# A change to a kernel

A Trainium2 kernel in Tile. Each change is traced through the code before it is run; then its result is given, and at the end why.

## The inputs

From the reference program:

~~~python
D_MODEL = 1024
BATCH = 1
SEQ = 1024
DEPTH = 1
MIX_WIDTH = D_MODEL
CONV_WIDTH = MIX_WIDTH // 2
FFT_WIDTH = MIX_WIDTH - CONV_WIDTH
GROUP_DIM = 64
CONV_HEADS = CONV_WIDTH // GROUP_DIM
FFT_GROUPS = FFT_WIDTH // GROUP_DIM
IN_PROJ_WIDTH = 3 * CONV_WIDTH + FFT_WIDTH
CONV_K = 3
MEM_LEN = 256
XATTN_HEADS = 4
XATTN_HEAD_DIM = D_MODEL // XATTN_HEADS
N_EXPERTS = 32
TOP_K = 4
D_EXPERT = D_MODEL
SWIGLU_LIMIT = 7.0
SWIGLU_ALPHA = 1.702
ROW_BLOCK = 128
EPS = 1e-5
kernel_name = "hymba_conv_fnet_xmem_moe_encoder"
_drawn_inputs = setup_inputs
def setup_inputs(seed: int = 0) -> dict:
    key = jax.random.key(seed)
    ks = jax.random.split(key, 24)
    f32 = jnp.float32
    def nrm(k, shape, scale):
        return jax.random.normal(k, shape, f32) * scale
    def gain(k, shape):
        return 1.0 + 0.02 * jax.random.normal(k, shape, f32)
    L = DEPTH
    return {
        "x": nrm(ks[0], (BATCH, SEQ, D_MODEL), 1.0),
        "mem": nrm(ks[1], (BATCH, MEM_LEN, D_MODEL), 1.0),
        "norm_mix": gain(ks[2], (L, D_MODEL)),
        "w_in": nrm(ks[3], (L, D_MODEL, IN_PROJ_WIDTH), D_MODEL ** -0.5),
        "conv_w": nrm(ks[4], (L, CONV_K, CONV_WIDTH), CONV_K ** -0.5),
        "g_conv_out": gain(ks[5], (L, CONV_WIDTH)),
        "g_fft_out": gain(ks[6], (L, FFT_WIDTH)),
        "w_out": nrm(ks[7], (L, MIX_WIDTH, D_MODEL), MIX_WIDTH ** -0.5),
        "norm_xattn": gain(ks[8], (L, D_MODEL)),
        "norm_mem": gain(ks[9], (L, D_MODEL)),
        "w_q": nrm(ks[10], (L, D_MODEL, D_MODEL), D_MODEL ** -0.5),
        "w_k": nrm(ks[11], (L, D_MODEL, D_MODEL), D_MODEL ** -0.5),
        "w_v": nrm(ks[12], (L, D_MODEL, D_MODEL), D_MODEL ** -0.5),
        "w_o": nrm(ks[13], (L, D_MODEL, D_MODEL), D_MODEL ** -0.5),
        "norm_ffn": gain(ks[14], (L, D_MODEL)),
        "w_router": nrm(ks[15], (L, D_MODEL, N_EXPERTS), D_MODEL ** -0.5),
        "b_router": nrm(ks[16], (L, N_EXPERTS), 0.01),
        "w_gate_up": nrm(ks[17], (L, N_EXPERTS, D_MODEL, 2 * D_EXPERT), D_MODEL ** -0.5),
        "b_gate_up": nrm(ks[18], (L, N_EXPERTS, 2 * D_EXPERT), 0.02),
        "w_down": nrm(ks[19], (L, N_EXPERTS, D_EXPERT, D_MODEL), D_EXPERT ** -0.5),
        "b_down": nrm(ks[20], (L, N_EXPERTS, D_MODEL), 0.02),
        "norm_final": gain(ks[21], (D_MODEL,)),
    }
def setup_inputs(seed=0):
    import zlib
    import numpy as np
    out = dict(_drawn_inputs(seed))
    spreads = {}
    factors = {'norm_xattn': 6.783,
     'norm_mem': 4.567,
     'b_gate_up': 20.724,
     'b_down': 23.789,
     'norm_final': 7.56,
     'norm_ffn': 5.135,
     'b_router': 6.892}
    for name, (base, spread) in spreads.items():
        noise = np.random.default_rng([zlib.crc32(name.encode()), seed]).standard_normal(out[name].shape)
        drawn = base * np.exp(spread * noise) if base else spread * noise
        out[name] = __import__('jax').numpy.asarray(drawn.astype(out[name].dtype))
    for name, factor in factors.items():
        out[name] = (out[name] * factor).astype(out[name].dtype)
    return out
~~~

## The kernel

This version passes the check below. Parts that the changes do not touch are left out, as marked.

~~~python
from contextlib import ExitStack
import numpy as np
import concourse.bass as bass
import concourse.tile as tile
from concourse import mybir
from concourse.bass import ds
from concourse._compat import with_exitstack
F32 = mybir.dt.float32
F32R = mybir.dt.float32r
BF16 = mybir.dt.bfloat16
I32 = mybir.dt.int32
U32 = mybir.dt.uint32
AF = mybir.ActivationFunctionType
ALU = mybir.AluOpType
AX = mybir.AxisListType
P = 128
S = 1024
D = 1024
KT = D // P
H2 = 512
HF = 256
NE = 32
ESTR = S + P
EPS = 1e-5
LIMIT = 7.0
ALPHA = 1.702
N64 = 2
N32 = 18
STATIC = NE - 1
EARLY = 6
NBLK = 64
RAWS = 9
HELD = 6
AHEAD = 4
V_GMIX, V_GXA, V_GMEM, V_GFFN, V_GC, V_GF, V_CW = 0, 8, 16, 24, 32, 36, 40
C_ID, C_TRI, C_COS, C_SIN, C_ALT = 0, 128, 256, 384, 512
def rem_rows(r):
    if r < N64 or r == STATIC:
        return 64
    return 32 if r < N32 else 0
def rank_order():
    heavy, light = list(range(N32)), list(range(N32, STATIC))
    n, nl = len(heavy) + len(light), len(light)
    order = [STATIC]
    for i in range(n):
        order.append(light.pop(0) if (i + 1) * nl // n > i * nl // n else heavy.pop(0))
    return order
@with_exitstack
def kernel_body(ctx: ExitStack, tc: tile.TileContext, A, out, dbg=None):
    nc = tc.nc
    PS = bass.MemoryType.PSUM
    cp = ctx.enter_context(tc.tile_pool(name="cp", bufs=1))
    dp = ctx.enter_context(tc.tile_pool(name="dp", bufs=1, space=bass.MemoryType.DRAM))
    mp = ctx.enter_context(tc.tile_pool(name="mp", bufs=1))
    mmp = ctx.enter_context(tc.tile_pool(name="mmp", bufs=4, space=PS))
    tpp = ctx.enter_context(tc.tile_pool(name="tpp", bufs=2, space=PS))
    smp = ctx.enter_context(tc.tile_pool(name="smp", bufs=2, space=PS))
    ordered = ExitStack()
    ordered.enter_context(tc.manual_schedule())
    def mm_bank(name="mm"):
        return mmp.tile([P, H2], F32, name=name, tag="mm")
    def tp_bank(name="tp"):
        return tpp.tile([P, H2], F32, name=name, tag="tp")
    def sm_bank(name="sm"):
        return smp.tile([P, H2], F32, name=name, tag="sm")
    def s8(name, shape, dt=F32):
        return mp.tile(list(shape), dt, name=name, tag="s8", bufs=20)
    def s4(name, shape, dt=F32):
        return mp.tile(list(shape), dt, name=name, tag="s4", bufs=7)
    def t2(name, shape=(P, H2), dt=F32):
        return mp.tile(list(shape), dt, name=name, tag="t2", bufs=6)
    def small(name, shape, dt=F32, bufs=1):
        return mp.tile(list(shape), dt, name=name, bufs=bufs)
    def dump(name, ap):
        if dbg and name in dbg:
            nc.gpsimd.dma_start(out=dbg[name], in_=ap)
    def f(ap):
        return ap.bitcast(F32)
    def rsqrt(dst, v, tmp):
        nc.vector.tensor_scalar(tmp.bitcast(I32), v.bitcast(I32), 1, None, op0=ALU.logical_shift_right)
        nc.vector.tensor_scalar(dst.bitcast(I32), tmp.bitcast(I32), -1.0, float(0x5F3759DF), op0=ALU.mult, op1=ALU.add)
        for _ in range(3):
            nc.vector.scalar_tensor_tensor(tmp, dst, v, dst, op0=ALU.mult, op1=ALU.mult)
            nc.vector.tensor_scalar(tmp, tmp, -0.5, 1.5, op0=ALU.mult, op1=ALU.add)
            nc.vector.tensor_tensor(dst, dst, tmp, op=ALU.mult)
    def split(src, dh, dl, scale=None):
        if scale is None:
            nc.scalar.activation(dh, src, AF.Copy)
            nc.vector.tensor_tensor(dl, src, f(dh), op=ALU.subtract)
        else:
            nc.scalar.activation(dh, src, AF.Copy, scale=scale)
            nc.vector.scalar_tensor_tensor(dl, src, scale, f(dh), op0=ALU.mult, op1=ALU.subtract)
    fill = []
    def mm3(ps, pairs, start=True, stop=True):
        n = len(pairs)
        for i, ((lh, ll), (rh, rl)) in enumerate(pairs):
            nc.tensor.matmul(ps, lh, rh, start=start and i == 0, stop=False)
            nc.tensor.matmul(ps, lh, rl, start=False, stop=False)
            nc.tensor.matmul(ps, ll, rh, start=False, stop=stop and i == n - 1)
            if fill:
                fill.pop(0)()
    def sum_cols(srcs):
        b = sm_bank("colps")
        k = 0
        for src in srcs:
            for j in range(src.shape[-1] // P):
                def one(k=k, s=src[:, j * P:(j + 1) * P]):
                    nc.tensor.matmul(b[:, k:k + 1], s, ones[:, 0:1], start=True, stop=True)
                fill.append(one)
                k += 1
        return b[:, :k]
# ... lines 112 to 124 left out
    def rms_diag(c):
        k = c.shape[-1]
        dg = t2("dg")
        nc.vector.tensor_tensor(dg[:, :k * P].rearrange("p (k t) -> p k t", k=k), ident[:, None, :].to_broadcast([P, k, P]),
                                c[:, :, None].to_broadcast([P, k, P]), op=ALU.mult)
        return dg[:, :k * P]
    def rms_row(dg, dst):
        ps = sm_bank("rowps")[:, :dg.shape[-1]]
        nc.tensor.matmul(ps, ones, dg, start=True, stop=True)
        nc.scalar.activation(dst, ps, AF.Copy)
    def sq_acc(src, acc, first, eng=nc.vector):
        n = src.shape[-1]
        if first:
            nc.scalar.activation(acc, src, AF.Square)
        else:
            q = t2("sq")
            nc.scalar.activation(q[:, :n], src, AF.Square)
            eng.tensor_tensor(acc, acc, q[:, :n], op=ALU.add)
    acc_d = dp.tile([S + P, D], F32, name="acc_d")
    h_d = dp.tile([S + P, D], F32, name="h_d")
    x1_d = dp.tile([2, KT, P, H2], F32, name="x1_d")
    tab_d = dp.tile([NE * ESTR, 2], I32, name="tab_d")
    ov_d = dp.tile([NBLK, 2], I32, name="ov_d")
    hs = [slice(h * H2, (h + 1) * H2) for h in range(2)]
# ... lines 149 to 156 left out
    def load_w(n, pieces=1, between=None):
        while len(raws) < min(n, len(specs)):
            src, kt = specs[len(raws)]
            raw = s4("wraw", [P, kt, S // kt])
            m = kt // pieces
            for q in range(pieces):
                nc.sync.dma_start(out=raw[:, q * m:(q + 1) * m], in_=src[:, q * m:(q + 1) * m])
                if between:
                    between(q)
            raws.append(raw)
    def split_part(raw, t, q, m):
        split(raw[:, q * m:(q + 1) * m], t[0][:, q * m:(q + 1) * m], t[1][:, q * m:(q + 1) * m])
    def new_part(i):
        kt = raws[i].shape[1]
        parts.append((s4("wh", [P, kt, S // kt], F32R), s4("wl", [P, kt, S // kt], F32R)))
        return parts[-1]
    def split_w(n):
        while len(parts) < min(n, len(specs)):
            i = len(parts)
            split_part(raws[i], new_part(i), 0, raws[i].shape[1])
    def next_w(ahead=1):
        i = used[0]
        used[0] += 1
        load_w(i + 2 + ahead)
        split_w(i + 1 + ahead)
        return parts[i]
    vec = cp.tile([P, 52], F32, name="vec")
    nc.scalar.dma_start(out=vec, in_=A["vec"])
    cst = cp.tile([P, 2 * P], F32, name="cst")
    ident = cst[:, C_ID:C_ID + P]
    ones = cp.tile([P, P], F32, name="ones")
    nc.vector.memset(ones, 1.0)
    nc.scalar.activation(ones[:, 0:1], ones[:, 0:1], AF.Copy)
    brt = cp.tile([P, NE], F32, name="brt")
    iot = cp.tile([P, NE], F32, name="iot")
    iote = cp.tile([P, NE], F32, name="iote")
    ioti = cp.tile([P, NE], I32, name="ioti")
    tri = cp.tile([P, P], BF16, name="tri")
    oneb = cp.tile([P, P], BF16, name="oneb")
    msum = cp.tile([P, NE], F32, name="msum")
    msb = cp.tile([P, NE], BF16, name="msb")
    tokid = cp.tile([P, 8], I32, name="tokid")
    eid = cp.tile([64, 8], F32, name="eid")
    jd = cp.tile([P, 2], F32, name="jd")
    def consts():
        nc.scalar.dma_start(out=brt, in_=A["b_router"].partition_broadcast(P))
        nc.scalar.dma_start(out=eid, in_=A["eid"])
        nc.scalar.dma_start(out=jd, in_=A["jd"])
        nc.gpsimd.iota(ioti, pattern=[[1, NE]], base=0, channel_multiplier=0)
        nc.gpsimd.iota(tokid, pattern=[[P, 8]], base=P, channel_multiplier=1)
        nc.vector.tensor_copy(iot, ioti)
        nc.vector.tensor_scalar(iote, iot, float(ESTR), None, op0=ALU.mult)
        nc.vector.tensor_copy(tri, cst[:, C_TRI:C_TRI + P])
        nc.vector.memset(oneb, 1.0)
        nc.vector.memset(msum, 0.0)
        nc.vector.memset(msb, 0.0)
# ... lines 213 to 216 left out
    def xk(h, k):
        return xh[h][k // 4][:, k % 4, :], xl[h][k // 4][:, k % 4, :]
    def load_x(h, g):
        for q in range(4):
            nc.sync.dma_start(out=xraw[h][g][:, q, :], in_=A["xT"][h, g * 4 + q])
    def split_x(h, kk):
        g, k = kk // 4, kk % 4
        split(xraw[h][g][:, k, :], xh[h][g][:, k, :], xl[h][g][:, k, :], scale=vec[:, V_GMIX + kk:V_GMIX + kk + 1])
    def sum_x(h, kk, sx):
        sq_acc(xraw[h][kk // 4][:, kk % 4, :], sx, kk == 0)
    def z_mm(w, h, bank=mm_bank):
        ps = bank()
        mm3(ps, [((w[0][:, k, :], w[1][:, k, :]), xk(h, k)) for k in range(KT)])
        return ps
    uT = [s8(f"uT{h}", [P, 4, H2]) for h in range(2)]
    def u_out(ps, ct, h):
        nc.vector.tensor_tensor(uT[h][:, ct, :], ps, row1[:, h, :], op=ALU.mult)
# ... lines 234 to 247 left out
    pu = [z_mm(w0, 0)]
# ... lines 249 to 278 left out
    AB = []
# ... lines 280 to 309 left out
    def fold_pe(ct):
        if not AB:
            AB.extend([[s8(f"ab{i}{q}", [P, 4, H2], F32R) for q in range(2)] for i in range(2)])
        th, tl = folds[ct][:, :4, :], folds[ct][:, 4:, :]
        for i in range(2):
            ps = mm_bank()
            for j in range(4):
                s = slice((j % 2) * P, (j % 2 + 1) * P)
                mm3(ps[:, j * P:(j + 1) * P], [((th[:, 2 * i + j // 2, s], tl[:, 2 * i + j // 2, s]),
                                                (chd[:, i, 0, :], chd[:, i, 1, :]))])
            split(ps, AB[i][0][:, ct, :], AB[i][1][:, ct, :])
# ... lines 321 to 354 left out
    def nothing():
        pass
    def fold_first():
        for i in range(2):
            split(cs[i], chd[:, i, 0, :], chd[:, i, 1, :])
        fold_dve(0)
    def fold_next(ct):
        def go():
            fold_pe(ct)
            if ct < 3:
                fold_dve(ct + 1)
        return go
    dtab = []
    def dft_tables():
        dtab.extend([s8("dth", [P, 8, HF], F32R), s8("dtl", [P, 8, HF], F32R)])
        for i in range(4):
            raw = t2("dtr")
            nc.sync.dma_start(out=raw, in_=A["dft"][:, i * H2:(i + 1) * H2])
            rv = raw.rearrange("p (a b) -> p a b", a=2)
            split(rv, dtab[0][:, 2 * i:2 * i + 2, :], dtab[1][:, 2 * i:2 * i + 2, :])
# ... lines 375 to 378 left out
    def mem_k(k):
        return mraw[0][:, k, :] if k < 4 else mraw[k // 2 - 1][:, k % 2, :]
    def load_mem():
        mraw.append(s4("memr", [P, 4, HF]))
        nc.sync.dma_start(out=mraw[0], in_=A["memT"][:, 0:4, :])
        for g in range(2):
            mraw.append(t2("memr2", [P, 2, HF]))
            nc.sync.dma_start(out=mraw[1 + g], in_=A["memT"][:, 4 + 2 * g:6 + 2 * g, :])
    mem = {}
    def mem_squares():
        mq = mem["q"] = t2("mq", [P, 2, HF])
        for k in range(KT):
            nc.scalar.activation(mq[:, min(k, 1), :], mem_k(k), AF.Square)
            if k:
                nc.vector.tensor_tensor(mq[:, 0, :], mq[:, 0, :], mq[:, 1, :], op=ALU.add)
    def mem_rms():
        mem["r"] = rms_diag(rms_cols(sum_cols([mem["q"][:, 0, :]]), D))
    def mem_norm():
        mq = mem["q"]
        rms_row(mem["r"], mq[:, 1, :])
        for k in range(KT):
            nc.vector.scalar_tensor_tensor(mem_k(k), mem_k(k), vec[:, V_GMEM + k:V_GMEM + k + 1], mq[:, 1, :],
                                           op0=ALU.mult, op1=ALU.mult)
# ... lines 402 to 405 left out
    def seq_mm(ct):
        sb = []
        for i in range(2):
            ps = mm_bank()
            for j in range(2):
                mm3(ps[:, j * HF:(j + 1) * HF],
                    [((AB[i][0][:, ct, (2 * j + nt) * P:(2 * j + nt + 1) * P], AB[i][1][:, ct, (2 * j + nt) * P:(2 * j + nt + 1) * P]),
                      (dtab[0][:, (2 * i + j) * 2 + nt, :], dtab[1][:, (2 * i + j) * 2 + nt, :])) for nt in range(2)])
            sb.append(ps)
        return sb
# ... lines 416 to 447 left out
    def mem_mm():
        wh, wl = next_w()
        ps = tp_bank()
        mm3(ps[:, :HF], [((wh[:, k, :], wl[:, k, :]), (mh[:, k, :], ml[:, k, :])) for k in range(KT)])
        return ps
    def mem_out(j, ps):
        if j < KT:
            split(ps[:, :HF], kth[:, j, :], ktl[:, j, :])
        else:
            nc.scalar.activation(vT[:, j - KT, :], ps[:, :HF], AF.Copy)
    sq = {0: sq0[0], 1: sq0[1]}
    ps = {}
# ... lines 460 to 462 left out
        ps[j] = mem_mm()
# ... lines 464 to 501 left out
    def logit_scale():
        rs = rms_cols(sum_cols(row4), D, 256.0)
        nrs = small("nrs", [P, 8])
        nc.vector.tensor_scalar(nrs, rs, -1.0, None, op0=ALU.mult)
        sc.extend([rs, nrs])
    pT, late = [], []
    def flush():
        while late:
            late.pop(0)()
# ... lines 511 to 513 left out
        for hh in range(2):
# ... lines 515 to 527 left out
        st = small("st", [P, 8], bufs=4)
# ... lines 529 to 550 left out
            def back(pr=pr, h=h, tsl=tsl):
                if pt[h] is None:
                    pt[h] = (s8(f"pth{hp}{h}", [P, 4, H2], F32R), s8(f"ptl{hp}{h}", [P, 4, H2], F32R))
                tb = tp_bank()
                for j in range(4):
                    nc.tensor.transpose(tb[:, j * P:(j + 1) * P], pr[:, j * P:(j + 1) * P], ident)
                split(tb.rearrange("p (a b) -> p a b", a=4), pt[h][0][:, :, tsl], pt[h][1][:, :, tsl])
# ... lines 558 to 560 left out
    def split_v(t):
        if t == 5:
            vt.extend([s8("vth", [P, KT, HF], F32R), s8("vtl", [P, KT, HF], F32R)])
        if t >= 5 and t < 7:
            s = slice((t - 5) * 4, (t - 4) * 4)
            split(vT[:, s, :], vt[0][:, s, :], vt[1][:, s, :])
    M = scores_matrix(0)
    logit_scale()
    scores(0, M, lambda t: None)
    M = scores_matrix(1)
    scores(1, M, split_v)
    VW = []
# ... lines 573 to 594 left out
    gff = s4("gff", [P, D])
# ... lines 596 to 603 left out
    tiles = [dict() for _ in range(8)]
    BT = []
    def tile_a(t, x2, c0):
        T = tiles[t]
        tsl = slice(t * P - c0, t * P - c0 + P)
        T["xt"] = s4("xt", [P, D])
        T["ht"] = s4("ht", [P, D])
        T["lp"] = sm_bank("lgps")
        for q in range(2):
            tb = tp_bank()
            for j in range(4):
                nc.tensor.transpose(tb[:, j * P:(j + 1) * P], x2(q * 4 + j)[:, tsl], ident)
            nc.scalar.activation(T["xt"][:, q * H2:(q + 1) * H2], tb, AF.Copy)
        for k in range(KT):
            nc.tensor.matmul(T["lp"][:, :NE], x2(k)[:, tsl], wr[:, k, :], start=k == 0, stop=k == KT - 1)
        T["r3"] = small("r3", [P, 4], bufs=2)
        nc.scalar.activation(T["ht"], T["xt"], AF.Square, accum_out=T["r3"][:, 0:1])
    def tile_b(t):
        T = tiles[t]
        r3 = T["r3"]
        nc.vector.tensor_scalar(r3[:, 0:1], r3[:, 0:1], 1.0 / D, EPS, op0=ALU.mult, op1=ALU.add)
        rsqrt(r3[:, 1:2], r3[:, 0:1], r3[:, 2:3])
        lg = small("lg", [P, NE], bufs=2)
        nc.vector.scalar_tensor_tensor(lg, T["lp"][:, :NE], r3[:, 1:2], brt, op0=ALU.mult, op1=ALU.add)
        nc.gpsimd.tensor_scalar(T["ht"], T["xt"], r3[:, 1:2], None, op0=ALU.mult)
        nc.gpsimd.tensor_tensor(T["ht"], T["ht"], gff, op=ALU.mult)
        nc.scalar.dma_start(out=h_d[(t + 1) * P:(t + 2) * P, :], in_=T["ht"])
        w = T["w"] = small("rt", [P, 32], bufs=2)
        ix = small("rix", [P, 8], U32, bufs=2)
        nc.vector.max(out=w[:, 0:8], in_=lg)
        nc.vector.max_index(out=ix, in_max=w[:, 0:8], in_values=lg)
        nc.vector.tensor_scalar(w[:, 8:9], w[:, 0:1], -1.0, None, op0=ALU.mult)
        nc.scalar.activation(w[:, 9:13], w[:, 0:4], AF.Exp, bias=w[:, 8:9], accum_out=w[:, 13:14])
        nc.vector.tensor_copy(w[:, 16:20], ix[:, 0:4])
        oh = T["oh"] = mp.tile([P, 4, NE], F32, name="oh", tag="oh", bufs=3)
        nc.vector.tensor_tensor(oh, iot[:, None, :].to_broadcast([P, 4, NE]),
                                w[:, 16:20, None].to_broadcast([P, 4, NE]), op=ALU.is_equal)
        mk = T["mk"] = small("mk", [P, NE], bufs=2)
        nc.vector.tensor_reduce(mk, oh.rearrange("p k e -> p e k"), axis=AX.X, op=ALU.add)
        T["mkb"] = small("mkb", [P, NE], BF16, bufs=2)
        nc.vector.tensor_copy(T["mkb"], mk)
        nc.vector.reciprocal(w[:, 14:15], w[:, 13:14])
        nc.vector.tensor_scalar(w[:, 24:28], w[:, 9:13], w[:, 14:15], None, op0=ALU.mult)
        ow = mp.tile([P, 4, NE], F32, name="ow", tag="oh", bufs=3)
        nc.vector.tensor_tensor(ow, oh, w[:, 24:28, None].to_broadcast([P, 4, NE]), op=ALU.mult)
        T["wd"] = small("wd", [P, NE], bufs=2)
        nc.vector.tensor_reduce(T["wd"], ow.rearrange("p k e -> p e k"), axis=AX.X, op=ALU.add)
    def tile_c(t):
        T = tiles[t]
        ps = T["ps"] = sm_bank("posps")
        nc.tensor.matmul(ps[:, :NE], tri, T["mkb"], start=True, stop=False)
        nc.tensor.matmul(ps[:, :NE], oneb, msb, start=False, stop=True)
        nc.tensor.transpose(ps[:NE, HF:HF + P], T["wd"], ident)
        T["wdT"] = t2("wdT", [NE, P])
        nc.scalar.activation(T["wdT"], ps[:NE, HF:HF + P], AF.Copy)
    def tile_d(t):
        T = tiles[t]
        w, oh = T["w"], T["oh"]
        nc.vector.tensor_tensor(msum, msum, T["mk"], op=ALU.add)
        nc.vector.tensor_copy(msb, msum)
        sb = small("sb", [P, NE], bufs=2)
        nc.vector.tensor_tensor(sb, T["ps"][:, :NE], iote, op=ALU.add)
        nc.vector.tensor_tensor(oh, oh, sb[:, None, :].to_broadcast([P, 4, NE]), op=ALU.mult)
        nc.vector.tensor_reduce(w[:, 20:24], oh, axis=AX.X, op=ALU.add)
        sl = small("slot", [P, 4], I32, bufs=4)
        nc.vector.tensor_copy(sl, w[:, 20:24])
        pl = small("pl", [P, 4, 2], I32, bufs=4)
        nc.vector.tensor_copy(pl[:, :, 0], tokid[:, t:t + 1].to_broadcast([P, 4]))
        nc.vector.tensor_copy(f(pl[:, :, 1]), w[:, 24:28])
        spacer = small("spacer", [1, 4])
        for k in range(4):
            i = nc.gpsimd.indirect_dma_start(out=tab_d[:, :], out_offset=bass.IndirectOffsetOnAxis(ap=sl[:, k:k + 1], axis=0),
                                             in_=pl[:, k, :], in_offset=None)
            for o in scat:
                tc.declare_no_dep(i.ins, o.ins, reason="slots are distinct")
            scat.append(i)
            nc.gpsimd.memset(spacer, 0.0)
    def tile_e(t):
        T = tiles[t]
        for c in range(2):
            ps = mm_bank("bd")
            nc.tensor.matmul(ps, T["wdT"], bdn[:, hs[c]], start=True, stop=True)
            nc.vector.tensor_tensor(T["xt"][:, hs[c]], ps, T["xt"][:, hs[c]], op=ALU.add)
        nc.scalar.dma_start(out=acc_d[(t + 1) * P:(t + 2) * P, :], in_=T["xt"])
    order = rank_order()
    ready, ex = [False, False], []
    st = [None] * NE
    ch = {}
    nload, nsplit = [0], [0]
    dead = [0]
    def prologue(i):
        r = order[i]
        m = rem_rows(r)
        e = 0 if r == STATIC else nc.sync.value_load(ordr[0:1, r:r + 1], min_val=0, max_val=NE - 1)
        s = st[i] = dict(r=r, m=m, G=128 // m if m else 0, src=A["w_exp"][ds(e, 1)].rearrange("o j p f -> (o j) p f"), e=e)
        if r != STATIC:
            tables(i)
            if m:
                rem_tables(i)
    def gather(dst, src, idx, m):
        nc.gpsimd.indirect_dma_start(out=dst[:m], out_offset=None, in_=src[:, :],
                                     in_offset=bass.IndirectOffsetOnAxis(ap=idx[:m, 0:1], axis=0))
    def scatter_add(dst, idx, src):
        nc.gpsimd.indirect_dma_start(out=dst, out_offset=bass.IndirectOffsetOnAxis(ap=idx, axis=0),
                                     in_=src, in_offset=None, compute_op=ALU.add)
    def tables(i):
        s = st[i]
        s["idx"] = small("idx", [P, 2], I32, bufs=3)
        nc.sync.dma_start(out=s["idx"], in_=tab_d[ds(s["e"] * ESTR, P), :])
        s["xg"] = s4("xg", [P, D])
        gather(s["xg"], h_d if i else h_d[:(EARLY + 1) * P], s["idx"], P)
    def rem_tables(i):
        s = st[i]
        m, G = s["m"], s["G"]
        idr = s["idr"] = small("idr", [P, 2], I32, bufs=2)
        for g in range(G):
            nc.sync.dma_start(out=idr[g * m:(g + 1) * m], in_=tab_d[ds(s["e"] * ESTR + P, m), :])
        s["xgr"] = s4("xgr", [P, D])
        gather(s["xgr"], h_d, idr, m)
    def load_more():
        while nload[0] < NE * 12 and nload[0] - dead[0] < RAWS:
            q = nload[0]
            if q == NE * 12 - 12 + HELD and not ready[1]:
                return
            i, j = q // 12, q % 12
            if j == 0:
                if i and not ready[0]:
                    return
                prologue(i)
            raw = s8("raw", [P, 4, H2])
            nc.sync.dma_start(out=raw, in_=st[i]["src"][j].rearrange("p (k f) -> p k f", k=4))
            ch[q] = [raw, None, None]
            nload[0] += 1
    def split_to(n):
        while nsplit[0] < min(n, nload[0]):
            q = nsplit[0]
            c = ch[q]
            c[1], c[2] = s8("eh", [P, 4, H2], F32R), s8("el", [P, 4, H2], F32R)
            split(c[0], c[1], c[2])
            nsplit[0] += 1
            if not st[q // 12]["m"]:
                dead[0] += 1
    def glu(hdst, pg, pu, n, m):
        g, sg, u = t2("g"), t2("sg"), t2("u")
        nc.vector.tensor_scalar(g[:m, :n], pg, LIMIT, None, op0=ALU.min)
        nc.scalar.activation(sg[:m, :n], g[:m, :n], AF.Sigmoid, scale=ALPHA)
        nc.vector.tensor_scalar(u[:m, :n], pu, LIMIT, -LIMIT, op0=ALU.min, op1=ALU.max)
        nc.vector.tensor_tensor(g[:m, :n], g[:m, :n], sg[:m, :n], op=ALU.mult)
        nc.vector.scalar_tensor_tensor(hdst, u[:m, :n], 1.0, g[:m, :n], op0=ALU.add, op1=ALU.mult)
    def transpose_split(src, dst, q):
        tb = tp_bank()
        for j in range(4):
            nc.tensor.transpose(tb[:, j * P:(j + 1) * P], src(j), ident)
        tv = tb.rearrange("p (a b) -> p a b", a=4)
        split(tv, dst[:, 0, q * 4:q * 4 + 4, :], dst[:, 1, q * 4:q * 4 + 4, :])
    def x_main(i, q):
        s = st[i]
        if q == 0:
            s["xt"] = s8("xthl", [P, 2, KT, P], F32R)
        transpose_split(lambda j: s["xg"][:, (q * 4 + j) * P:(q * 4 + j + 1) * P], s["xt"], q)
    def x_rem(i):
        s = st[i]
        m = s["m"]
        xr = s["xr"] = s4("xrt", [P, KT, m])
        idf = small("idf", [P, 1], bufs=2)
        s["ids"] = small("ids", [P, 1], I32, bufs=2)
        nc.vector.tensor_copy(idf, s["idr"][:, 0:1])
        nc.vector.scalar_tensor_tensor(s["ids"], idf, float(s["G"]), jd[:, 0:1] if m == 32 else jd[:, 1:2],
                                       op0=ALU.mult, op1=ALU.add)
        tb = tp_bank()
# ... lines 774 to 789 left out
        _, wh, wl = ch[12 * i + j]
        ps = s[key]
# ... lines 792 to 810 left out
        ps = s[key]
        lhs = s["xr"] if j < 8 else s["hr"]
# ... lines 813 to 817 left out
    def glu_main(i, c):
        s = st[i]
        s[f"h{c}"] = t2("hh")
        glu(s[f"h{c}"], s[f"g{c}"], s[f"u{c}"], H2, P)
    def h_main(i, c):
        s = st[i]
        if c == 0:
            s["ht"] = s8("hthl", [P, 2, KT, P], F32R)
        transpose_split(lambda j: s[f"h{c}"][:, j * P:(j + 1) * P], s["ht"], c)
    def glu_rem(i, c):
        s = st[i]
        n = 2 * H2 // s["G"]
        s[f"hr{c}"] = t2("hr")
        glu(s[f"hr{c}"][:64, :n], s[f"r{c}"][:64, :n], s[f"r{c}"][64:, :n], n, 64)
# ... lines 832 to 837 left out
        tb = tp_bank()
        for j in range(n // P):
            nc.tensor.transpose(tb[:, j * 64:(j + 1) * 64], s[f"hr{c}"][:64, j * P:(j + 1) * P], ident[:64, :64])
        dst = s["hr"][:, c * 4:c * 4 + 4, :]
# ... lines 842 to 846 left out
    def y_main(i):
        s = st[i]
        y = s4("y", [P, D])
        for c in range(2):
            nc.scalar.activation(y[:, hs[c]], s[f"d{c}"], AF.Copy, scale=f(s["idx"][:, 1:2]))
        scatter_add(acc_d[:, :], s["idx"][:, 0:1], y)
    def y_rem(i):
        s = st[i]
        n = 2 * H2 // s["G"]
        yr = t2("yr")
        nc.scalar.activation(yr[:, :n], s["rd"][:, :n], AF.Copy, scale=f(s["idr"][:, 1:2]))
        scatter_add(acc_d.rearrange("r (b w) -> (r b) w", w=n), s["ids"], yr[:, :n])
    def expert(i, hook=None, last=False):
        s = st[i]
        m, postponed = s["m"], s["r"] == STATIC
        inline = m and not postponed
        for j in range(12):
            q = 12 * i + j
            load_more()
            if hook and j in hook:
                hook[j]()
            main_mm(i, j)
            if m and j % 2 and not (postponed and j < 8):
                rem_mm(i, j)
            if j == 3:
                glu_main(i, 0)
            if j == 4 and inline:
                glu_rem(i, 0)
            if j == 5:
                h_main(i, 0)
            if j == 6 and inline:
                h_rem(i, 0)
            if j == 7:
                glu_main(i, 1)
                if postponed:
                    x_rem(i)
                    for p in (1, 3):
                        rem_mm(i, p)
                    glu_rem(i, 0)
                    load_more()
                    for p in (5, 7):
                        rem_mm(i, p)
                    glu_rem(i, 1)
                    load_more()
                    h_rem(i, 0)
            if j == 8:
                h_main(i, 1)
                if inline:
                    glu_rem(i, 1)
            if j == 9:
                if m:
                    h_rem(i, 1)
                if i + 1 < NE:
                    x_main(i + 1, 0)
            if j == 10 and i + 1 < NE:
                x_main(i + 1, 1)
                if st[i + 1]["m"]:
                    x_rem(i + 1)
            if j == 11 and not last:
                y_main(i)
                if m:
                    y_rem(i)
            load_more()
            split_to(q + (AHEAD if j in (2, 6) else AHEAD + 1))
    def early():
        ps = sm_bank("exps")
        nc.tensor.matmul(ps[:, 0:1], oneb, msb[:, 0:1], start=True, stop=True)
        e = small("ex", [P, 1])
        nc.vector.tensor_scalar(e, ps[:, 0:1], -1.0, float(P), op0=ALU.mult, op1=ALU.add)
        nc.vector.tensor_scalar(e, e, 0.0, None, op0=ALU.max)
        nc.vector.tensor_tensor(iote[:, 0:1], iote[:, 0:1], e, op=ALU.add)
        ex.append(e)
    def bias_table():
        BT.append(s8("BT", [P, 2 * D], F32R))
        nc.vector.memset(f(BT[0]), 0.0)
        for q in range(2):
            braw = s4("braw", [64, D])
            for i in range(2):
                nc.scalar.dma_start(out=braw[i * 32:(i + 1) * 32], in_=A["b_gate_up"][:, q * D:(q + 1) * D])
            qs = slice(q * D, (q + 1) * D)
            nc.scalar.activation(BT[0][:64, qs], braw, AF.Copy)
            nc.vector.tensor_tensor(BT[0][32:64, qs], braw[32:64], f(BT[0][32:64, qs]), op=ALU.subtract)
    def x2_chunk(c0, cn, hooks):
# ... lines 930 to 937 left out
        for ft in range(KT):
# ... lines 939 to 942 left out
            V = VW[ft // 4]
# ... lines 944 to 949 left out
    def step(t, x2, c0):
        if t > 0:
            tile_c(t - 1)
        tile_a(t, x2, c0)
        if t > 0:
            tile_d(t - 1)
        tile_b(t)
        if t > 0:
            tile_e(t - 1)
# ... lines 959 to 961 left out
    def early_rows():
        tile_c(5)
        tile_d(5)
        tile_e(5)
        early()
# ... lines 967 to 983 left out
    def count_order():
        ps = sm_bank("cntps")
# ... lines 986 to 1004 left out
        ready[0] = True
# ... lines 1006 to 1012 left out
        nc.vector.tensor_scalar(sel, iob, float(P), None, op0=ALU.mult)
# ... lines 1014 to 1027 left out
        nc.vector.tensor_copy(ordr[:, NE:NE + 1], ps4[:1, 2 * NBLK:2 * NBLK + 1])
        nc.scalar.dma_start(out=ov_d.rearrange("(o b) c -> o b c", o=1), in_=lst)
        dump("ordr", ordr)
        dump("tab", tab_d)
        dump("lst", ov_d)
    def h0():
        tile_c(6)
        tile_d(6)
    def h1():
        tile_b(7)
        tile_e(6)
    def h2():
        tile_c(7)
        tile_d(7)
    def h3():
        tile_e(7)
        count_order()
    def h4():
        rem_tables(0)
    expert(0, {1: h0, 2: h1, 3: h2, 4: h3, 5: h4})
    expert(1)
    nblk = nc.values_load(ordr[0:1, NE:NE + 1], min_val=0, max_val=NBLK)
    for i in range(2, NE - 1):
        expert(i)
    ordered.close()
    with tc.For_i(0, nblk, 1) as it:
        row = small("row", [1, 2], I32)
        nc.sync.dma_start(out=row, in_=ov_d[ds(it, 1), :])
        e = nc.sync.value_load(row[0:1, 0:1], min_val=0, max_val=NE - 1)
        base = nc.sync.value_load(row[0:1, 1:2], min_val=0, max_val=NE * ESTR - P)
        idx = small("idx", [P, 2], I32, bufs=3)
        nc.sync.dma_start(out=idx, in_=tab_d[ds(base, P), :])
        x = s4("oxg", [P, D])
        gather(x, h_d, idx, P)
        xt, ht = s4("oxt", [P, KT, P]), s4("oht", [P, KT, P])
        for q in range(2):
            tb = tp_bank()
            for j in range(4):
                nc.tensor.transpose(tb[:, j * P:(j + 1) * P], x[:, (q * 4 + j) * P:(q * 4 + j + 1) * P], ident)
            nc.scalar.activation(xt[:, q * 4:q * 4 + 4, :], tb.rearrange("p (a b) -> p a b", a=4), AF.Copy)
        src = A["w_exp"][ds(e, 1)].rearrange("o j p f -> (o j) p f")
        oraw = [s8("oraw", [P, 4, H2]) for _ in range(2)]
        def prod(lhs, js, bias):
            ps = mm_bank()
            if bias is not None:
                brow = t2("brow")
                nc.sync.dma_start(out=brow[0:1], in_=A["b_gate_up"][ds(e, 1), bias:bias + H2])
                nc.tensor.matmul(ps, ones[0:1, :], brow[0:1], start=True, stop=False)
            for g in range(2):
                raw = oraw[g]
                nc.sync.dma_start(out=raw, in_=src[js[g]].rearrange("p (k f) -> p k f", k=4))
                for k in range(4):
                    nc.tensor.matmul(ps, lhs[:, g * 4 + k, :], raw[:, k, :], start=bias is None and g == 0 and k == 0,
                                     stop=g == 1 and k == 3)
            return ps
        for c in range(2):
            pg = prod(xt, (4 * c, 4 * c + 2), c * H2)
            pu = prod(xt, (4 * c + 1, 4 * c + 3), D + c * H2)
            hh = t2("hh")
            glu(hh, pg, pu, H2, P)
            tb = tp_bank()
            for j in range(4):
                nc.tensor.transpose(tb[:, j * P:(j + 1) * P], hh[:, j * P:(j + 1) * P], ident)
            nc.scalar.activation(ht[:, c * 4:c * 4 + 4, :], tb.rearrange("p (a b) -> p a b", a=4), AF.Copy)
        yo = s4("yo", [P, D])
        for c in range(2):
            pd = prod(ht, (8 + c, 10 + c), None)
            nc.scalar.activation(yo[:, hs[c]], pd, AF.Copy, scale=f(idx[:, 1:2]))
        scatter_add(acc_d[:, :], idx[:, 0:1], yo)
    ordered.enter_context(tc.manual_schedule())
    z = NE - 1
    ready[1] = True
    gfin = s4("gfin", [P, D])
    nc.scalar.dma_start(out=gfin, in_=A["norm_final"].partition_broadcast(P))
    base = s4("base", [P, D])
    gather(base, acc_d, st[z]["idx"], P)
    def norm_rows(a, q, r, eng):
        nc.scalar.activation(q, a, AF.Square, accum_out=r[:, 0:1])
        nc.vector.tensor_scalar(r[:, 0:1], r[:, 0:1], 1.0 / D, EPS, op0=ALU.mult, op1=ALU.add)
        rsqrt(r[:, 1:2], r[:, 0:1], r[:, 2:3])
        eng.tensor_scalar(a, a, r[:, 1:2], None, op0=ALU.mult)
        eng.tensor_tensor(a, a, gfin, op=ALU.mult)
    fa = []
    def final_load():
        if len(fa) < 8:
            t = len(fa)
            fa.append(s4("fa", [P, D]))
            nc.sync.dma_start(out=fa[t], in_=acc_d[(t + 1) * P:(t + 2) * P, :])
    def final(t):
        def go():
            if t == 0:
                final_load()
                final_load()
            final_load()
            norm_rows(fa[t], s4("fq", [P, D]), small("fr", [P, 4], bufs=4), nc.gpsimd)
            nc.sync.dma_start(out=out[(t + 1) * P:(t + 2) * P, :], in_=fa[t])
        return go
    expert(z, {j + 2: final(j) for j in range(8)}, last=True)
    s = st[z]
    for c in range(2):
        nc.vector.scalar_tensor_tensor(base[:, hs[c]], s[f"d{c}"], f(s["idx"][:, 1:2]), base[:, hs[c]], op0=ALU.mult, op1=ALU.add)
    norm_rows(base, s4("fq", [P, D]), small("fr", [P, 4], bufs=4), nc.vector)
    nc.gpsimd.indirect_dma_start(out=out[:, :], out_offset=bass.IndirectOffsetOnAxis(ap=s["idx"][:, 0:1], axis=0),
                                 in_=base, in_offset=None)
    ordered.close()
def _tables():
    n = np.arange(256)
    tabs = []
    for fn in (np.cos, np.sin):
        for e in range(2):
            t = fn(2.0 * np.pi * ((n[:, None] * (2 * n[None, :] + e)) % S) / S).astype(np.float32)
            tabs.append(t.reshape(2, P, 256).transpose(1, 0, 2).reshape(P, H2))
    dft = np.concatenate(tabs, axis=1)
    c = np.arange(P)
    same = (c[:, None] // 64) == (c[None, :] // 64)
    a64 = 2.0 * np.pi * (((c[:, None] % 64) * (c[None, :] % 64)) % 64) / 64
    cst = np.zeros((P, 768), np.float32)
    cst[:, C_ID:C_ID + P] = np.eye(P)
    cst[:, C_TRI:C_TRI + P] = c[:, None] < c[None, :]
    cst[:, C_COS:C_COS + P] = np.where(same, np.cos(a64), 0.0) / 256.0
    cst[:, C_SIN:C_SIN + P] = np.where(same, np.sin(a64), 0.0) / 256.0
    cst[:, C_ALT:C_ALT + 256] = np.where(n % 2, -1.0, 1.0)[None, :]
    eid = np.zeros((64, 8), np.float32)
    e = np.arange(64) % NE
    eid[:, 0] = e
    eid[:, 1] = e != 0
    eid[:, 2] = np.where(e == 0, -64.0, 0.0)
    eid[:, 3] = [P + rem_rows(r) for r in e]
    eid[:, 4] = e == 0
    jd = np.stack([c // 32, c // 64], 1).astype(np.float32)
    return dict(dft=dft, cst=cst, eid=eid, jd=jd)
def _cols(w, n):
    return w.reshape(w.shape[0] // P, P, w.shape[1] // n, n).transpose(2, 1, 0, 3)
def _heads(w):
    return w.reshape(4, 2, P, 2, H2).transpose(0, 3, 2, 1, 4)
def layout(inputs):
    a = {k: np.asarray(v) for k, v in inputs.items()}
    def col(v):
        return v.reshape(-1, P).T
# ... lines 1167 to 1186 left out
def kernel(**inputs):
# ... lines 1188 to 1191 left out
    for name, a in layout(inputs).items():
        arrays[f"in_{name}"] = a
        args[name] = nc.dram_tensor(f"in_{name}", a.shape, mybir.dt.from_np(a.dtype), kind="ExternalInput").ap()
    res = nc.dram_tensor("out_dram", (S + P, D), F32, kind="ExternalOutput").ap()
# ... lines 1196 to 1200 left out
~~~

## The check

Each version is built for the chip and then run in the instruction-level simulator with its race detector on. The run must end, and the outputs must be finite and agree with the reference within bounds. A version can fail by a data race, a semaphore race, a deadlock, NaN or inf, wrong values, a read of memory that it has not written, or a refusal by the build. The simulator fills memory that was never written with NaN and refuses most reads of bytes that still belong to an earlier tile. Tile gives a tile its slot at its first write; tiles of one tag take their slots in the order in which the code first writes them, while other ready work may be reordered; a deadlock over slots is found when the kernel is built.

## Change 1, to the kernel above

~~~diff
--- before.py
+++ after.py
@@ -30,7 +30,7 @@
 EARLY = 6
 NBLK = 64
 RAWS = 9
-HELD = 6
+BEYOND = 4
 AHEAD = 4
 V_GMIX, V_GXA, V_GMEM, V_GFFN, V_GC, V_GF, V_CW = 0, 8, 16, 24, 32, 36, 40
 C_ID, C_TRI, C_COS, C_SIN, C_ALT = 0, 128, 256, 384, 512
@@ -80,7 +80,11 @@
         nc.vector.tensor_scalar(tmp.bitcast(I32), v.bitcast(I32), 1, None, op0=ALU.logical_shift_right)
         nc.vector.tensor_scalar(dst.bitcast(I32), tmp.bitcast(I32), -1.0, float(0x5F3759DF), op0=ALU.mult, op1=ALU.add)
         for _ in range(3):
-            nc.vector.scalar_tensor_tensor(tmp, dst, v, dst, op0=ALU.mult, op1=ALU.mult)
+            if v.shape[-1] == 1:
+                nc.vector.scalar_tensor_tensor(tmp, dst, v, dst, op0=ALU.mult, op1=ALU.mult)
+            else:
+                nc.vector.tensor_tensor(tmp, dst, dst, op=ALU.mult)
+                nc.vector.tensor_tensor(tmp, tmp, v, op=ALU.mult)
             nc.vector.tensor_scalar(tmp, tmp, -0.5, 1.5, op0=ALU.mult, op1=ALU.add)
             nc.vector.tensor_tensor(dst, dst, tmp, op=ALU.mult)
     def split(src, dh, dl, scale=None):
@@ -625,8 +629,7 @@
         rsqrt(r3[:, 1:2], r3[:, 0:1], r3[:, 2:3])
         lg = small("lg", [P, NE], bufs=2)
         nc.vector.scalar_tensor_tensor(lg, T["lp"][:, :NE], r3[:, 1:2], brt, op0=ALU.mult, op1=ALU.add)
-        nc.gpsimd.tensor_scalar(T["ht"], T["xt"], r3[:, 1:2], None, op0=ALU.mult)
-        nc.gpsimd.tensor_tensor(T["ht"], T["ht"], gff, op=ALU.mult)
+        nc.vector.scalar_tensor_tensor(T["ht"], T["xt"], r3[:, 1:2], gff, op0=ALU.mult, op1=ALU.mult)
         nc.scalar.dma_start(out=h_d[(t + 1) * P:(t + 2) * P, :], in_=T["ht"])
         w = T["w"] = small("rt", [P, 32], bufs=2)
         ix = small("rix", [P, 8], U32, bufs=2)
@@ -686,7 +689,7 @@
             nc.vector.tensor_tensor(T["xt"][:, hs[c]], ps, T["xt"][:, hs[c]], op=ALU.add)
         nc.scalar.dma_start(out=acc_d[(t + 1) * P:(t + 2) * P, :], in_=T["xt"])
     order = rank_order()
-    ready, ex = [False, False], []
+    ready, ex = [False], []
     st = [None] * NE
     ch = {}
     nload, nsplit = [0], [0]
@@ -723,8 +726,6 @@
     def load_more():
         while nload[0] < NE * 12 and nload[0] - dead[0] < RAWS:
             q = nload[0]
-            if q == NE * 12 - 12 + HELD and not ready[1]:
-                return
             i, j = q // 12, q % 12
             if j == 0:
                 if i and not ready[0]:
@@ -743,8 +744,8 @@
             nsplit[0] += 1
             if not st[q // 12]["m"]:
                 dead[0] += 1
-    def glu(hdst, pg, pu, n, m):
-        g, sg, u = t2("g"), t2("sg"), t2("u")
+    def glu(hdst, pg, pu, n, m, tmp=None):
+        g, sg, u = tmp or (t2("g"), t2("sg"), t2("u"))
         nc.vector.tensor_scalar(g[:m, :n], pg, LIMIT, None, op0=ALU.min)
         nc.scalar.activation(sg[:m, :n], g[:m, :n], AF.Sigmoid, scale=ALPHA)
         nc.vector.tensor_scalar(u[:m, :n], pu, LIMIT, -LIMIT, op0=ALU.min, op1=ALU.max)
@@ -1047,87 +1048,105 @@
     expert(0, {1: h0, 2: h1, 3: h2, 4: h3, 5: h4})
     expert(1)
     nblk = nc.values_load(ordr[0:1, NE:NE + 1], min_val=0, max_val=NBLK)
+    def beyond():
+        ordered.close()
+        with tc.For_i(0, nblk, 1) as it:
+            row = small("row", [1, 2], I32)
+            nc.sync.dma_start(out=row, in_=ov_d[ds(it, 1), :])
+            e = nc.sync.value_load(row[0:1, 0:1], min_val=0, max_val=NE - 1)
+            base = nc.sync.value_load(row[0:1, 1:2], min_val=0, max_val=NE * ESTR - P)
+            idx = small("idx", [P, 2], I32, bufs=3)
+            nc.sync.dma_start(out=idx, in_=tab_d[ds(base, P), :])
+            x = s4("oxg", [P, D])
+            gather(x, h_d, idx, P)
+            xt, ht = s4("oxt", [P, KT, P]), s4("oht", [P, KT, P])
+            for q in range(2):
+                tb = tp_bank()
+                for j in range(4):
+                    nc.tensor.transpose(tb[:, j * P:(j + 1) * P], x[:, (q * 4 + j) * P:(q * 4 + j + 1) * P], ident)
+                nc.scalar.activation(xt[:, q * 4:q * 4 + 4, :], tb.rearrange("p (a b) -> p a b", a=4), AF.Copy)
+            src = A["w_exp"][ds(e, 1)].rearrange("o j p f -> (o j) p f")
+            oraw = [s8("oraw", [P, 4, H2]) for _ in range(2)]
+            brow = s4("brow", [1, H2])
+            hh, tmp = t2("hh"), (t2("g"), t2("sg"), t2("u"))
+            def prod(lhs, js, bias):
+                ps = mm_bank()
+                if bias is not None:
+                    nc.sync.dma_start(out=brow, in_=A["b_gate_up"][ds(e, 1), bias:bias + H2])
+                    nc.tensor.matmul(ps, ones[0:1, :], brow, start=True, stop=False)
+                for g in range(2):
+                    raw = oraw[g]
+                    nc.sync.dma_start(out=raw, in_=src[js[g]].rearrange("p (k f) -> p k f", k=4))
+                    for k in range(4):
+                        nc.tensor.matmul(ps, lhs[:, g * 4 + k, :], raw[:, k, :], start=bias is None and g == 0 and k == 0,
+                                         stop=g == 1 and k == 3)
+                return ps
+            for c in range(2):
+                pg = prod(xt, (4 * c, 4 * c + 2), c * H2)
+                pu = prod(xt, (4 * c + 1, 4 * c + 3), D + c * H2)
+                glu(hh, pg, pu, H2, P, tmp)
+                tb = tp_bank()
+                for j in range(4):
+                    nc.tensor.transpose(tb[:, j * P:(j + 1) * P], hh[:, j * P:(j + 1) * P], ident)
+                nc.scalar.activation(ht[:, c * 4:c * 4 + 4, :], tb.rearrange("p (a b) -> p a b", a=4), AF.Copy)
+            yo = x
+            for c in range(2):
+                pd = prod(ht, (8 + c, 10 + c), None)
+                nc.scalar.activation(yo[:, hs[c]], pd, AF.Copy, scale=f(idx[:, 1:2]))
+            scatter_add(acc_d[:, :], idx[:, 0:1], yo)
+        ordered.enter_context(tc.manual_schedule())
     for i in range(2, NE - 1):
-        expert(i)
-    ordered.close()
-    with tc.For_i(0, nblk, 1) as it:
-        row = small("row", [1, 2], I32)
-        nc.sync.dma_start(out=row, in_=ov_d[ds(it, 1), :])
-        e = nc.sync.value_load(row[0:1, 0:1], min_val=0, max_val=NE - 1)
-        base = nc.sync.value_load(row[0:1, 1:2], min_val=0, max_val=NE * ESTR - P)
-        idx = small("idx", [P, 2], I32, bufs=3)
-        nc.sync.dma_start(out=idx, in_=tab_d[ds(base, P), :])
-        x = s4("oxg", [P, D])
-        gather(x, h_d, idx, P)
-        xt, ht = s4("oxt", [P, KT, P]), s4("oht", [P, KT, P])
-        for q in range(2):
-            tb = tp_bank()
-            for j in range(4):
-                nc.tensor.transpose(tb[:, j * P:(j + 1) * P], x[:, (q * 4 + j) * P:(q * 4 + j + 1) * P], ident)
-            nc.scalar.activation(xt[:, q * 4:q * 4 + 4, :], tb.rearrange("p (a b) -> p a b", a=4), AF.Copy)
-        src = A["w_exp"][ds(e, 1)].rearrange("o j p f -> (o j) p f")
-        oraw = [s8("oraw", [P, 4, H2]) for _ in range(2)]
-        def prod(lhs, js, bias):
-            ps = mm_bank()
-            if bias is not None:
-                brow = t2("brow")
-                nc.sync.dma_start(out=brow[0:1], in_=A["b_gate_up"][ds(e, 1), bias:bias + H2])
-                nc.tensor.matmul(ps, ones[0:1, :], brow[0:1], start=True, stop=False)
-            for g in range(2):
-                raw = oraw[g]
-                nc.sync.dma_start(out=raw, in_=src[js[g]].rearrange("p (k f) -> p k f", k=4))
-                for k in range(4):
-                    nc.tensor.matmul(ps, lhs[:, g * 4 + k, :], raw[:, k, :], start=bias is None and g == 0 and k == 0,
-                                     stop=g == 1 and k == 3)
-            return ps
-        for c in range(2):
-            pg = prod(xt, (4 * c, 4 * c + 2), c * H2)
-            pu = prod(xt, (4 * c + 1, 4 * c + 3), D + c * H2)
-            hh = t2("hh")
-            glu(hh, pg, pu, H2, P)
-            tb = tp_bank()
-            for j in range(4):
-                nc.tensor.transpose(tb[:, j * P:(j + 1) * P], hh[:, j * P:(j + 1) * P], ident)
-            nc.scalar.activation(ht[:, c * 4:c * 4 + 4, :], tb.rearrange("p (a b) -> p a b", a=4), AF.Copy)
-        yo = s4("yo", [P, D])
-        for c in range(2):
-            pd = prod(ht, (8 + c, 10 + c), None)
-            nc.scalar.activation(yo[:, hs[c]], pd, AF.Copy, scale=f(idx[:, 1:2]))
-        scatter_add(acc_d[:, :], idx[:, 0:1], yo)
-    ordered.enter_context(tc.manual_schedule())
+        expert(i, {BEYOND: beyond} if i == NE - 2 else None)
     z = NE - 1
-    ready[1] = True
-    gfin = s4("gfin", [P, D])
-    nc.scalar.dma_start(out=gfin, in_=A["norm_final"].partition_broadcast(P))
-    base = s4("base", [P, D])
-    gather(base, acc_d, st[z]["idx"], P)
-    def norm_rows(a, q, r, eng):
-        nc.scalar.activation(q, a, AF.Square, accum_out=r[:, 0:1])
-        nc.vector.tensor_scalar(r[:, 0:1], r[:, 0:1], 1.0 / D, EPS, op0=ALU.mult, op1=ALU.add)
-        rsqrt(r[:, 1:2], r[:, 0:1], r[:, 2:3])
-        eng.tensor_scalar(a, a, r[:, 1:2], None, op0=ALU.mult)
-        eng.tensor_tensor(a, a, gfin, op=ALU.mult)
-    fa = []
+    fa, fr = [], []
+    fin = {}
+    def scale_cols(r, n):
+        nc.vector.tensor_scalar(r[:, 0, :n], r[:, 0, :n], 1.0 / D, EPS, op0=ALU.mult, op1=ALU.add)
+        rsqrt(r[:, 1, :n], r[:, 0, :n], r[:, 2, :n])
     def final_load():
-        if len(fa) < 8:
-            t = len(fa)
-            fa.append(s4("fa", [P, D]))
-            nc.sync.dma_start(out=fa[t], in_=acc_d[(t + 1) * P:(t + 2) * P, :])
-    def final(t):
+        gfin = fin["g"] = s4("gfin", [P, D])
+        nc.scalar.dma_start(out=gfin, in_=A["norm_final"].partition_broadcast(P))
+        base = fin["base"] = s4("base", [P, D])
+        gather(base, acc_d, st[z]["idx"], P)
+        for q in range(4):
+            fa.append(s8("fa", [P, 2, D]))
+            nc.sync.dma_start(out=fa[q], in_=acc_d[(2 * q + 1) * P:(2 * q + 3) * P, :].rearrange("(a p) d -> p a d", a=2))
+    def final_squares(u):
         def go():
-            if t == 0:
-                final_load()
-                final_load()
-            final_load()
-            norm_rows(fa[t], s4("fq", [P, D]), small("fr", [P, 4], bufs=4), nc.gpsimd)
-            nc.sync.dma_start(out=out[(t + 1) * P:(t + 2) * P, :], in_=fa[t])
+            fr.append(small("fr", [P, 3, 4], bufs=2))
+            for t in range(4):
+                nc.scalar.activation(t2("fq", [P, D], BF16), fa[2 * u + t // 2][:, t % 2, :], AF.Square, accum_out=fr[u][:, 0, t:t + 1])
         return go
-    expert(z, {j + 2: final(j) for j in range(8)}, last=True)
-    s = st[z]
-    for c in range(2):
+    def final_cols(u):
+        return lambda: scale_cols(fr[u], 4)
+    def final_store(q):
+        def go():
+            for a in range(2):
+                t = (q % 2) * 2 + a
+                nc.vector.scalar_tensor_tensor(fa[q][:, a, :], fa[q][:, a, :], fr[q // 2][:, 1, t:t + 1], fin["g"], op0=ALU.mult, op1=ALU.mult)
+            nc.sync.dma_start(out=out[(2 * q + 1) * P:(2 * q + 3) * P, :].rearrange("(a p) d -> p a d", a=2), in_=fa[q])
+        return go
+    def last_add(c):
+        s, base = st[z], fin["base"]
+        if c == 0:
+            fin["r"] = small("fr", [P, 3, 4], bufs=2)
+        r = fin["r"]
         nc.vector.scalar_tensor_tensor(base[:, hs[c]], s[f"d{c}"], f(s["idx"][:, 1:2]), base[:, hs[c]], op0=ALU.mult, op1=ALU.add)
-    norm_rows(base, s4("fq", [P, D]), small("fr", [P, 4], bufs=4), nc.vector)
-    nc.gpsimd.indirect_dma_start(out=out[:, :], out_offset=bass.IndirectOffsetOnAxis(ap=s["idx"][:, 0:1], axis=0),
+        nc.scalar.activation(t2("fq", [P, D], BF16)[:, :H2], base[:, hs[c]], AF.Square, accum_out=r[:, 0, 2 + c:3 + c])
+    def seq(*fs):
+        def go():
+            for g in fs:
+                g()
+        return go
+    expert(z, {2: final_load, 4: final_squares(0), 5: seq(final_cols(0), final_store(0)), 6: final_store(1),
+               8: final_squares(1), 9: seq(final_cols(1), final_store(2)), 10: final_store(3),
+               11: lambda: last_add(0)}, last=True)
+    last_add(1)
+    base, r = fin["base"], fin["r"]
+    nc.vector.tensor_tensor(r[:, 0, 0:1], r[:, 0, 2:3], r[:, 0, 3:4], op=ALU.add)
+    scale_cols(r, 1)
+    nc.vector.scalar_tensor_tensor(base, base, r[:, 1, 0:1], fin["g"], op0=ALU.mult, op1=ALU.mult)
+    nc.gpsimd.indirect_dma_start(out=out[:, :], out_offset=bass.IndirectOffsetOnAxis(ap=st[z]["idx"][:, 0:1], axis=0),
                                  in_=base, in_offset=None)
     ordered.close()
 def _tables():
~~~

### Trace

**Step 1. Hunks in order.**
- Constants: `HELD` goes, `BEYOND = 4` comes.
- `rsqrt`: two `tensor_tensor` products when `v` is wider than one column.
- `tile_b`: one VectorE `scalar_tensor_tensor` writes `T["ht"]` instead of two GpSimd operations.
- `ready` has one element. `load_more` loses its stop at chunk 378.
- `glu` takes an optional `tmp` triple of t2 tiles.
- The overflow loop moves into `beyond()`, a hook at j=4 of expert 30. Inside it `brow` moves to tag s4, `yo = x`, and `hh`, g, sg, u are made once. Tags: s8 (2 `oraw`), s4 (`oxg`, `oxt`, `oht`, `brow`), t2 (4), mm, tp, `idx`, `row`.
- The final norm loads four s8 tiles `fa` [P,2,D], squares into BF16 t2 tiles, uses `fr` [P,3,4] with bufs=2, and stores in pairs. `base` is squared in halves.

**Step 2. `rsqrt`.** With n=4, `v` is `r[:,0,:4]`, tmp is `r[:,2,:4]` and dst is `r[:,1,:4]`. tmp = dst·dst, then tmp·v, is the same Newton term. The shift writes tmp before it is read. All operands are fp32 in SBUF, so the step closes.

**Step 3. `tile_b`.** `T["xt"]` is written by ScalarE, `gff` by its load, and the scalar `r3[:, 1:2]` by `rsqrt`. `T["ht"]` held squares nobody reads, and (xt·r)·gff is the old product. Both tensor inputs start at partition 0, so the quadrant hazard in the Trainium skill's VectorE page does not arise.

**Step 4. Which experts surround the hook?** `rank_order` has n=31, nl=13. `order[31]` comes from i=30: 403//31=13 against 390//31=12, so light, m=0. `order[30]` comes from i=29: 390//31=12 against 377//31=12, so heavy. It is the last heavy rank, 17, and `rem_rows(17)` is 32. Expert 30 is therefore inline with m=32, and its raws stay needed until `rem_mm`.

**Step 5. What does s8 (bufs=20) hold in ordinary running?** Check the count on a heavy expert at the end of j=5. Raws not dead: 9, from `nload[0] - dead[0] < RAWS`. Pairs split ahead: `split_to(q + 5)` leaves q+1..q+4, 8 tiles. Then `xthl` (main products up to j=7), `hthl` (made at j=5) and `BT`. The sum is 9+8+1+1+1 = 20, exactly the slots. The line that raises `dead` in `rem_mm` is left out. With two chunks freed per odd j, the figure matches the constant, and a light expert gives the same 20 through `split_to`.

**Step 6. s8 at the hook, expert 30, j=4, q=364.** At j=3 `rem_mm` is done with chunks 360..363, so dead=364. `load_more` at the end of j=3 runs nload up to 373, giving live raws 364..372, nine tiles. Chunk 372 triggers `prologue(31)`. Then `split_to(363 + 5)` gives nsplit=368. Chunks 364..367 have eh/el, eight tiles, all read by `main_mm` at j=4..7. The hook is called before `main_mm(30, 4)`, so chunk 364's pair is live too. `load_more` at the top of j=4 adds nothing, since 373-364=9. `xthl` of expert 30 is needed for j=4..7. `BT` is the bias table for this expert and the next. `hthl` of expert 30 is not made until j=5, and that of expert 29 is finished. Live: 9+8+1+1 = 19. One slot is free.

**Step 7. What does the loop ask of s8?** `oraw = [s8("oraw", ...) for _ in range(2)]`. The first `prod` writes `oraw[0]` at g=0 and `oraw[1]` at g=1. `oraw[0]` is rewritten and read in every later `prod`, six in all, so it cannot be released before `oraw[1]` gets its slot. The need is 19+2 = 21 against 20. Could one of the 19 be released in time? Raws 364..367 await `rem_mm` at j=5 and j=7; 368..371 await their split and `rem_mm`; 372 awaits its split; the pairs await `main_mm`; `xthl` awaits j=4..7; `BT` awaits later bias products. Every one of those readers is written after the loop; the first product there opens a new mm bank and each split writes new s8 tiles, which in tag order come behind the loop's, and the other products follow the first in the written order. The `oraw[1]` load has no slot to get.

**Step 8. Did the old place have room?** After expert 30, nload stopped at 378 and split was 376. Raws 376 and 377 (chunks of an m=0 expert die at the split), 8 pair tiles, `xthl` and `BT` make 12, plus 2 is 14. The old position fitted comfortably, and the new one is different in kind.

**Step 9. The other tags in the loop.** t2 has `hh` of expert 30 (made at j=3, read at j=5) plus `hh`, g, sg, u: 5 of 6. s4 has `xg` of expert 31 and `xrt` of expert 30, plus 4 loop tiles: 6 of 7, if the left-out `h_rem` has made nothing yet. `idx`: experts 30 and 31 plus the loop's is 3 of 3. `brow` is written by its DMA before each bias matmul. `yo = x` overwrites `x` after the transposes have read it, which Tile orders.

**Step 10. Final part.** At j=2 of expert 31 split is 378 and nload 384: 6 raws, 8 pair tiles, `xthl`, `BT` = 16, plus 4 `fa` = 20. This just fits. `hthl` at j=5 comes after pairs are released and raws are split. `fr` has bufs=2, and its third tile at j=11 follows the last read of the first at j=6. `fin["base"]` and `fin["g"]` are written at j=2 before `last_add`. The acc_d reads follow `y_main(30)` and `y_rem(30)`, traced through one DRAM tile. BF16 squares are scratch; the sum is taken from `accum_out` in fp32 `fr`. In `last_add`, columns 2 and 3 are written before they are added into column 0. Nothing fails here.

**Step 11. Weighing.** The only fault found is s8 at the hook: 19 live tiles and two loop tiles that must coexist, with every release behind the loop. It does not depend on data or `nblk`, and slot allocation happens at build, before any simulation. The residual doubt is the left-out `dead` line in `rem_mm`; step 5's exact 20 supports the count. The forecast is a slot deadlock reported when the kernel is built.

Verdict before the run: it deadlocks (chance of passing: 12 in 100).

### Result

The version deadlocked.

~~~text
DeadlockException: Deadlock detected!
Tile oraw_17722 (needed by I-17670, BassTileLoopBlock from kernel.py::1053) is waiting for a slot of tag 's8' of pool 'mp' (bufs=20); only 19 of that tag's slots are held (by BT_5545, eh_17546, eh_17589, eh_17661, eh_17665, el_17547, el_17590, el_17662, el_17666, raw_17328, raw_17348, raw_17376, raw_17419, raw_17421, raw_17585, raw_17587, raw_17642, raw_17659, xthl_17460), but this control-flow block can't start until as many are free as its body uses.
If the tiles on a line above must be live at the same time, raise bufs= for their tag or give some of them another tag.
  line 1215, in kernel: with tile.TileContext(nc) as tc:
~~~

## Trying a fix

Step 7 found this fault. The message's 19 held s8 tiles are nine raws, eight eh and el tiles, `xthl` and `BT`; `oraw` needs two of the 20 slots. A repair must make the loop need one. Sharing one `oraw` leaves `BEYOND` and the prefetch unchanged.

~~~diff
--- before.py
+++ after.py
@@ -1067,5 +1067,5 @@
                 nc.scalar.activation(xt[:, q * 4:q * 4 + 4, :], tb.rearrange("p (a b) -> p a b", a=4), AF.Copy)
             src = A["w_exp"][ds(e, 1)].rearrange("o j p f -> (o j) p f")
-            oraw = [s8("oraw", [P, 4, H2]) for _ in range(2)]
+            oraw = s8("oraw", [P, 4, H2])
             brow = s4("brow", [1, H2])
             hh, tmp = t2("hh"), (t2("g"), t2("sg"), t2("u"))
@@ -1076,5 +1076,5 @@
                     nc.tensor.matmul(ps, ones[0:1, :], brow, start=True, stop=False)
                 for g in range(2):
-                    raw = oraw[g]
+                    raw = oraw
                     nc.sync.dma_start(out=raw, in_=src[js[g]].rearrange("p (k f) -> p k f", k=4))
                     for k in range(4):
~~~

The loop now asks s8 for one tile, and 19 plus 1 fills the 20 slots. Each load into `oraw` waits for the matmuls that read the previous chunk, an order Tile supplies. The counts for t2, s4 and `idx` in step 9 fit. The remaining risk is a second shortage hidden by this one, in a PSUM tag whose holders at j=4 are partly left out, or in the exact 20 at the `fa` loads. A pass is likely. Chance of passing: 83 in 100.

The patched version passed the check.

The run confirms that with one `oraw` the block gets its slots and that the shortage hid no second failure; the patched version was not run on a chip. The patch cures the fault, which is one of the build. It gives up the overlap of one chunk's load with the matmuls on the other. "A repair must make the loop need one" is too strong: lowering the `RAWS` limit until the hook would also free a slot.

## Why change 1 failed

The deciding rule comes from the message: a control-flow block "can't start until as many are free as its body uses". The tiles that hold the slots are read by products, splits and bias uses written after the loop and kept behind it by the order of first writes in mm and s8 and by the written order on PE, so none is freed first.

Before the change the loop stood after `expert(30)`, and `HELD` stopped loading at chunk 378, so both loop tiles found room.

On a chip. The build stops while the instructions are being ordered, so no program exists and nothing reaches a chip.

The trace in hindsight. The forecast was right, by the real cause. Steps 6 and 7 decided it. Step 7 argues from one `oraw` load finding no slot, while the message states the rule for the whole block; the count is the same. Step 4, on which their count rests, holds: expert 30 is rank 17 with 32 rows. Steps 5 and 6 rested on the left-out line that raises `dead` in `rem_mm`; the nine raws in the message settle the count at the hook. Step 9's s4 count rested on the left-out part of `h_rem`. The trace named no second fault, and the patched version met none.

To carry over. Wherever a control-flow block is placed in a Tile kernel, count for each tag the tiles still needed after that point, prefetched ones included, and add every slot that the block's body uses for tiles first written in it, since the block needs those free before it starts.
